# A change to a kernel

A Trainium2 kernel in Tile for eight cores. Each change is traced through the code before it is run; then its result is given, and at the end why.

## The inputs

From the reference program:

~~~python
D_MODEL = 1024
BATCH = 1
SEQ = 1024
DEPTH = 2
N_EVEN = (DEPTH + 1) // 2
N_ODD = DEPTH // 2
CHUNK = 128
EPS = 1e-6
F32 = jnp.float32
RET_HEADS = 4
RET_DK = 256
RET_DV = 256
RET_QK = RET_HEADS * RET_DK
RET_V = RET_HEADS * RET_DV
ROPE_BASE = 10000.0
SSD_INNER = D_MODEL
SSD_HEADDIM = 64
SSD_HEADS = SSD_INNER // SSD_HEADDIM
SSD_GROUPS = 2
SSD_HPG = SSD_HEADS // SSD_GROUPS
SSD_STATE = 128
SSD_CONV = 4
SSD_CONV_CH = SSD_INNER + 2 * SSD_GROUPS * SSD_STATE
IN_SIZES = (RET_QK, RET_QK, RET_V, RET_V, SSD_INNER, SSD_CONV_CH, SSD_HEADS)
IN_PROJ = sum(IN_SIZES)
MIX_WIDTH = RET_V + SSD_INNER
S5_GROUP = 16
S5_GROUPS = D_MODEL // S5_GROUP
S5_STATE = 64
D_FF = 4 * D_MODEL
kernel_name = "hybrid_retention_ssd_s5_trunk"
~~~

The reference program's inputs, by name, type and shape, before any split over the cores:

~~~text
x: bfloat16 [1, 1024, 1024]
pre_mix_norm: bfloat16 [2, 1024]
post_mix_norm: bfloat16 [2, 1024]
pre_mlp_norm: bfloat16 [2, 1024]
post_mlp_norm: bfloat16 [2, 1024]
w_in: bfloat16 [1, 1024, 6672]
conv_w: bfloat16 [1, 4, 1536]
conv_b: bfloat16 [1, 1536]
dt_bias: bfloat16 [1, 16]
a_log: bfloat16 [1, 16]
d_ssd: bfloat16 [1, 16]
ssd_norm: bfloat16 [1, 1024]
w_out: bfloat16 [1, 2048, 1024]
lam_re: bfloat16 [1, 64, 64]
lam_im: bfloat16 [1, 64, 64]
log_step: bfloat16 [1, 64]
b_re: bfloat16 [1, 64, 64, 16]
b_im: bfloat16 [1, 64, 64, 16]
c_re: bfloat16 [1, 64, 16, 64]
c_im: bfloat16 [1, 64, 16, 64]
d_s5: bfloat16 [1, 1024]
w_glu_a: bfloat16 [1, 1024, 1024]
w_glu_b: bfloat16 [1, 1024, 1024]
w_up: bfloat16 [2, 1024, 4096]
w_down: bfloat16 [2, 4096, 1024]
~~~

## The kernel

This version passes the check below. Parts that the changes do not touch are left out, as marked.

~~~python
import math
import numpy as np
import concourse.bass as bass
import concourse.tile as tile
from concourse import mybir
from concourse.masks import make_identity
from concourse.libnrt import PhysicalAddress, get_dma_mask_from_physical
from concourse.kernels.custom_comms.operand import DstId, remote_transfer
from concourse.kernels.custom_comms.mesh import tile_mesh_alltoall_device, tile_mesh_allgather_device
BF = mybir.dt.bfloat16
F32 = mybir.dt.float32
I32 = mybir.dt.int32
# ... lines 13 to 16 left out
EPS = 1e-6
TWO_PI = 2.0 * math.pi
MAGIC = 12582912.0
C1 = 6.28125
C2 = TWO_PI - 6.28125
# ... lines 22 to 35 left out
def _rotary_table():
    half = 128
    inv = 10000.0 ** (-np.arange(half, dtype=np.float64) / half)
    ang = np.arange(1024, dtype=np.float64)[:, None] * inv[None, :]
# ... lines 40 to 50 left out
def pair_send(tc, dst, src):
    with tc.collective(replica_groups=GROUPS, shared_outs=[dst], sems=2) as cc:
        passed = cc.remote_sem_update_broadcast(cc.sems[1]).ins
        for arm in tc.SwitchCoreId([mybir.EngineType.Pool], n=128):
            ps = arm.pa.phys
            pa = PhysicalAddress.from_phys(ps ^ 1)
            cc.remote_dma_fused([remote_transfer(dst_ids=[DstId(rid=pa.rid, pnc=pa.pnc)],
                                                 dma_engine_mask=get_dma_mask_from_physical(ps, ps ^ 1),
                                                 remote_sem=cc.sems[0].sem, src=src, dst=dst)])
        cc.wait_inc(cc.sems[0], 16, acquire=[dst])
        cc.wait_inc(cc.sems[1], passed.remote_sem_inc(), acquire=[dst])
def kernel(tc, ins, outs):
# ... lines 63 to 71 left out
    V, S, G, PE = nc.vector, nc.scalar, nc.gpsimd, nc.tensor
# ... lines 73 to 79 left out
    ):
        def ps_f32(name="mm"):
            return pp.tile([128, 512], F32, name=name, tag="mm")
        def ps_bf(name="tr"):
            return pp.tile([128, 1024], BF, name=name, tag="mm")
        def aux_f32():
            return paux.tile([128, 512], F32, name="aux", tag="aux")
        def aux_bf():
            return paux.tile([128, 1024], BF, name="auxb", tag="aux")
        pid = nc.sync.partition_id()
        xa = wp.tile([128, 1024], BF, name="xa")
# ... lines 91 to 99 left out
        S.dma_start(out=rows[0:16, :], in_=ins["pre_mix_norm"].rearrange("d (k p) -> (d k) p", p=128))
        S.dma_start(out=rows[16:32, :], in_=ins["pre_mlp_norm"].rearrange("d (k p) -> (d k) p", p=128))
        S.dma_start(out=rows[32:80, :], in_=ins["conv_w"][0].rearrange("t (k p) -> (t k) p", p=128))
        S.dma_start(out=rows[80:92, :], in_=ins["conv_b"].rearrange("a (k p) -> (a k) p", p=128))
        S.dma_start(out=rows[92:100, :], in_=ins["ssd_norm"].rearrange("a (k p) -> (a k) p", p=128))
        S.dma_start(out=rows[100:101, :], in_=ins["d_s5"][:, :])
        wdt = cp.tile([128, 8, 16], BF, name="wdt")
        win = ins["w_in"][0].rearrange("(k p) c -> p k c", p=128)
        G.dma_start(out=wdt[:], in_=win[:, :, 6656:6672])
        hp = cp.tile([128, 3, 16], BF, name="hp")
        G.dma_start(out=hp[:, 0, :], in_=ins["dt_bias"][0].partition_broadcast(128))
        G.dma_start(out=hp[:, 1, :], in_=ins["a_log"][0].partition_broadcast(128))
        G.dma_start(out=hp[:, 2, :], in_=ins["d_ssd"][0].partition_broadcast(128))
        dcol = cp.tile([128, 20], F32, name="dcol")
        G.dma_start(out=dcol[:], in_=dc_d[:, :])
# ... lines 115 to 126 left out
        lstep = cp.tile([128, 8], BF, name="lstep")
        b1 = cp.tile([128, 8, 16], BF, name="b1")
        b2 = cp.tile([128, 8, 16], BF, name="b2")
        bre = ins["b_re"][0].rearrange("g p c -> p g c")
        bim = ins["b_im"][0].rearrange("g p c -> p g c")
        cn1 = cp.tile([128, 128], BF, name="cn1")
        cn2 = cp.tile([128, 128], BF, name="cn2")
        cre = ins["c_re"][0].rearrange("g c p -> (g c) p")
        cim = ins["c_im"][0].rearrange("g c p -> (g c) p")
        wb = cp.tile([128, 4, 1024], BF, name="wb")
        def late_params():
            lam = wp.tile([16, 128], BF, name="lam", tag="kr")
            for half in range(2):
                sl = slice(64 * half, 64 * half + 64)
# ... lines 141 to 149 left out
            nc.sync.dma_start(out=cn2[:, 0:64], in_=cim)
            nc.sync.dma_start(out=cn2[:, 64:128], in_=cre)
            return lam
        for i in range(2):
            nc.sync.dma_start(out=wb[:, 2 * i, :], in_=ins["post_mix_norm"][i].partition_broadcast(128))
            nc.sync.dma_start(out=wb[:, 2 * i + 1, :], in_=ins["post_mlp_norm"][i].partition_broadcast(128))
        ident = cp.tile([128, 128], BF, name="ident")
        make_identity(nc, ident[:])
        tri = cp.tile([128, 128], BF, name="tri")
        G.memset(tri[:], 1.0)
        G.affine_select(out=tri[:], in_=tri[:], compare_op=ALU.is_ge, fill=0.0, base=0,
                        pattern=[[1, 128]], channel_multiplier=-1)
        ones = cp.tile([128, 128], BF, name="ones")
        G.memset(ones[:], 1.0)
        one_col = cp.tile([128, 1], F32, name="one_col")
        G.memset(one_col[:], 1.0)
        bdmask = cp.tile([128, 128], BF, name="bdmask")
        bd3 = bdmask[:].rearrange("p (g c) -> p g c", c=16)
        G.memset(bdmask[:], 1.0)
        G.affine_select(out=bd3, in_=bd3, compare_op=ALU.is_ge, fill=0.0, base=0,
                        pattern=[[-16, 8], [0, 16]], channel_multiplier=1)
        G.affine_select(out=bd3, in_=bd3, compare_op=ALU.is_ge, fill=0.0, base=15,
                        pattern=[[16, 8], [0, 16]], channel_multiplier=-1)
        parm = cp.tile([128, 2], F32, name="parm")
        V.tensor_reduce(out=parm[:, 0:1], in_=bdmask[:].rearrange("p (q r c) -> p r q c", r=2, c=16)[:, 0],
                        axis=mybir.AxisListType.XY, op=ALU.max)
        V.tensor_reduce(out=parm[:, 1:2], in_=bdmask[:].rearrange("p (q r c) -> p r q c", r=2, c=16)[:, 1],
                        axis=mybir.AxisListType.XY, op=ALU.max)
        sgn = cp.tile([128, 1], F32, name="sgn")
        G.memset(sgn[0:64, :], -1.0)
        G.memset(sgn[64:128, :], 1.0)
        cps = ps_bf()
        PE.transpose(cps[:, 0:128], rows[:], ident[:])
        cols = cp.tile([128, 128], F32, name="cols")
        V.tensor_copy(cols[:], cps[:, 0:128])
# ... lines 185 to 191 stand in the diff
            rsqrt_eps(r[:], ssq)
            return r
        def pre_norm(src, col0, dst, dst_off, name):
            junk = wp.tile([128, 1024], BF, name="junk")
            ssq = wp.tile([128, 1], F32, name=name + "_ssq")
            S.activation(out=junk[:], in_=src, func=ACT.Square, scale=1.0 / 32.0, accum_out=ssq[:])
            r = rstd_of(ssq[:], name + "_r")
            hn = wp.tile([128, 1024], BF, name="hn")
            V.tensor_scalar(out=hn[:], in0=src, scalar1=r[:], scalar2=None, op0=ALU.mult)
            tp = ps_bf()
            for k in range(8):
                PE.transpose(tp[:, k * 128:(k + 1) * 128], hn[:, k * 128:(k + 1) * 128], ident[:])
            V.tensor_tensor(out=dst[:, :, dst_off:dst_off + 128],
                            in0=tp[:].rearrange("p (k r) -> p k r", k=8),
                            in1=cols[:, col0:col0 + 8].unsqueeze(2).to_broadcast([128, 8, 128]), op=ALU.mult)
        hT = wp.tile([128, 8, 131], BF, name="hT")
        pre_norm(xa[:], 0, hT, 3, "n0")
        junkh = wp.tile([3, 1024], BF, name="junkh", tag="junk")
        ssqh = wp.tile([3, 1], F32, name="ssqh")
        S.activation(out=junkh[:], in_=xh[:], func=ACT.Square, scale=1.0 / 32.0, accum_out=ssqh[:])
        rh = rstd_of(ssqh[:], "rh", 3)
        V.tensor_tensor(out=rh[:], in0=rh[:], in1=hmask[:], op=ALU.mult)
        hnh = wp.tile([3, 1024], BF, name="hnh", tag="kr")
        V.tensor_scalar(out=hnh[:], in0=xh[:], scalar1=rh[:], scalar2=None, op0=ALU.mult)
        tph = ps_bf()
        for k in range(8):
            PE.transpose(tph[:, k * 4:k * 4 + 3], hnh[:, k * 128:(k + 1) * 128], ident[0:3, 0:3])
        V.tensor_tensor(out=hT[:, :, 0:3], in0=tph[:, 0:32].rearrange("p (k r) -> p k r", r=4)[:, :, 0:3],
                        in1=cols[:, 0:8].unsqueeze(2).to_broadcast([128, 8, 3]), op=ALU.mult)
        dps = ps_f32()
        for k in range(8):
            PE.matmul(dps[:, 0:16], hT[:, k, 3:131], wdt[:, k, :], start=k == 0, stop=k == 7)
# ... lines 224 to 226 left out
        S.activation(out=aneg[:], in_=hp[:, 1, :], func=ACT.Exp)
        V.tensor_tensor(out=dt[:], in0=dps[:, 0:16], in1=hp[:, 0, :], op=ALU.add)
        V.tensor_scalar(out=sp1[:], in0=dt[:], scalar1=-1.0, scalar2=None, op0=ALU.mult)
        V.tensor_tensor(out=sp1[:], in0=sp1[:], in1=dt[:], op=ALU.min)
        S.activation(out=sp1[:], in_=sp1[:], func=ACT.Exp)
        S.activation(out=sp1[:], in_=sp1[:], func=ACT.Ln, bias=one_col[:])
        V.scalar_tensor_tensor(out=dt[:], in0=dt[:], scalar=0.0, in1=sp1[:], op0=ALU.max, op1=ALU.add)
        dA = wp.tile([128, 16], F32, name="dA")
        V.scalar_tensor_tensor(out=dA[:], in0=dt[:], scalar=-1.0, in1=aneg[:], op0=ALU.mult, op1=ALU.mult)
        dAh = wp.tile([128, 2, 16], BF, name="dAh")
        V.tensor_copy(dAh[:, 0, :], dA[:])
        V.tensor_tensor(out=dAh[:, 1, :], in0=dA[:], in1=dAh[:, 0, :], op=ALU.subtract)
# ... lines 239 to 246 left out
        V.tensor_tensor(out=dst_[:], in0=cs[:, 16:32], in1=cs[:, 0:16], op=ALU.subtract)
        S.activation(out=dst_[:], in_=dst_[:], func=ACT.Exp)
        V.tensor_tensor(out=dst_[:], in0=dst_[:], in1=dt[:], op=ALU.mult)
        ecs = wp.tile([128, 32], F32, name="ecs")
        S.activation(out=ecs[:], in_=cs[:], func=ACT.Exp)
        seg = wp.tile([128, 16, 128], F32, name="seg")
# ... lines 253 to 263 left out
        Lm = wp.tile([128, 16, 128], BF, name="Lm")
        S.activation(out=Lm[:], in_=seg[:], func=ACT.Exp)
        dconv = cp.tile([128, 48, 128], BF, name="dconv")
# ... lines 267 to 271 left out
        xbcT = wp.tile([128, 12, 131], BF, name="xbcT")
# ... lines 273 to 278 left out
        xsr = wp.tile([128, 1280], BF, name="xsr")
# ... lines 280 to 303 left out
        V.tensor_tensor(out=X2[:], in0=xs4, in1=dst_[:].unsqueeze(2).to_broadcast([128, 16, 64]), op=ALU.mult)
        a1 = wp.tile([128, 8, 160], BF, name="a1")
        tdec = wp.tile([128, 2, 16], BF, name="tdec")
        V.tensor_copy(tdec[:, 0], ecs[:, 16:32])
        V.tensor_tensor(out=tdec[:, 1], in0=ecs[:, 16:32], in1=tdec[:, 0], op=ALU.subtract)
# ... lines 309 to 315 left out
        r1 = wp.tile([128, 8, 160], BF, name="r1")
        tile_mesh_alltoall_device(tc, r1[:], a1[:], replica_groups=GROUPS)
        G.tensor_tensor(out=X1[:], in0=xs4, in1=dt[:].unsqueeze(2).to_broadcast([128, 16, 64]), op=ALU.mult)
        G.tensor_tensor(out=X3[:], in0=xs4, in1=hp[:, 2, :].unsqueeze(2).to_broadcast([128, 16, 64]), op=ALU.mult)
# ... lines 320 to 342 left out
        tp = ps_bf()
# ... lines 344 to 355 left out
        a2 = wp.tile([128, 8, 256], BF, name="a2")
# ... lines 357 to 367 left out
        V.tensor_tensor(out=r1d[:], in0=r1[:, :, 128:144], in1=r1[:, :, 144:160], op=ALU.add)
# ... lines 369 to 377 left out
        s1 = wp.tile([128, 8, 128], BF, name="s1")
# ... lines 379 to 388 left out
        s2 = wp.tile([128, 8, 256], BF, name="s2")
# ... lines 390 to 397 left out
        V.tensor_tensor(out=sc[:], in0=sp[:].rearrange("p (h r) -> p h r", h=4), in1=rmask[:], op=ALU.mult)
# ... lines 399 to 402 left out
        V.tensor_tensor(out=cbm[:], in0=p[:, 0:256].rearrange("p (g r) -> p g r", g=2),
                        in1=tri[:].unsqueeze(1).to_broadcast([128, 2, 128]), op=ALU.mult)
# ... lines 405 to 415 left out
        w_o = [wblock(ins["w_out"][0][i * 512:(i + 1) * 512, :].rearrange("(k p) c -> p k c", p=128), 4, 1024)
               for i in range(4)]
        yT = wp.tile([128, 16, 128], BF, name="yT", tag="r2")
# ... lines 419 to 421 left out
        junk = wp.tile([128, 1024], BF, name="junk")
        s1v = s1[:].rearrange("p r (h q) -> p h r q", h=16)
        for g in range(2):
# ... lines 425 to 431 left out
            for hh in range(8):
                h = g * 8 + hh
                PE.matmul(pd[:, hh * 64:(hh + 1) * 64], Mm[:, h, :], X1[:, h, :], start=False, stop=hh == 7,
                          skip_group_check=True)
# ... lines 436 to 440 left out
            S.activation(out=junk[:, 0:512], in_=ys[:, g, :], func=ACT.Square, scale=512.0 ** -0.5,
                         accum_out=ssq2[:, g:g + 1])
# ... lines 443 to 445 left out
        tp = ps_bf()
        for k in range(8):
            PE.transpose(tp[:, k * 128:(k + 1) * 128], ysn[:, k // 4, (k % 4) * 128:(k % 4 + 1) * 128], ident[:])
        V.tensor_tensor(out=yT[:, 8:16, :], in0=tp[:].rearrange("p (k r) -> p k r", k=8),
                        in1=cols[:, 92:100].unsqueeze(2).to_broadcast([128, 8, 128]), op=ALU.mult)
# ... lines 451 to 455 left out
        for hp_ in range(2):
            p = ps_f32()
            for h2 in range(2):
                h = hp_ * 2 + h2
                o = p[:, h2 * 256:(h2 + 1) * 256]
                PE.matmul(o, sc[:, h, :], v[:, h * 256:(h + 1) * 256], start=True, stop=False)
                for half in range(2):
                    PE.matmul(o, qT[:, half, h, :],
                              s2[:, :, (h * 2 + half) * 32:(h * 2 + half + 1) * 32],
# ... lines 465 to 467 left out
            yps.append(p)
        V.tensor_tensor(out=rr[:], in0=mv[:, :, 1], in1=dcol[:, 12:16], op=ALU.mult)
        rsqrt_eps(rr[:], rr[:])
        V.tensor_tensor(out=rr[:], in0=rr[:], in1=dcol[:, 8:12], op=ALU.mult)
        for h in range(4):
            V.tensor_scalar(out=yr[:, h, :], in0=yps[h // 2][:, (h % 2) * 256:(h % 2 + 1) * 256],
                            scalar1=mv[:, h, 0:1], scalar2=rr[:, h:h + 1], op0=ALU.subtract, op1=ALU.mult)
        yrf = yr[:].rearrange("p h d -> p (h d)")
        V.tensor_tensor(out=yrf, in0=yrf, in1=zg[:, 1, :], op=ALU.mult)
        tp = ps_bf()
# ... lines 478 to 516 stand in the diff
                for n in range(4):
                    p = ps_f32()
                    for j in range(4):
                        for k in range(8):
                            PE.matmul(p[:, j * 128:(j + 1) * 128], ups[n][:, k, j * 128:(j + 1) * 128], h[:, k, :],
                                      start=k == 0, stop=k == 7)
                    rl = wp.tile([128, 512], BF, name=f"rl{n % 2}")
                    S.activation(out=rl[:], in_=p[:], func=ACT.Relu)
# ... lines 525 to 534 stand in the diff
            down_proj(f_pair, pacc_, True)
            part = wp.tile([128, 1024], BF, name="part")
            S.copy(part[:, 0:512], pacc_[0][:])
            V.tensor_copy(part[:, 512:1024], pacc_[1][:])
            part_in = wp.tile([128, 1024], BF, name="part_in")
# ... lines 540 to 703 stand in the diff
        tile_mesh_alltoall_device(tc, uT[:], hT3[:], replica_groups=GROUPS)
        uv = uT[:].rearrange("p r (j t) -> p t (r j)", t=8)
        PQ = wp.tile([128, 2, 8, 129], BF, name="PQ", tag="Mm")
        G.memset(PQ[:, :, :, 0:1], 0.0)
        pq_ = [ps_f32() for q in range(4)]
        for i in range(2):
            for r in range(2):
                for t in range(8):
                    for q in range(4):
                        c = (i * 2 + r) * 128
                        PE.matmul(pq_[q][:, c:c + 128], Wuv[32 * q:32 * q + 32, i, r, 7 - t, :],
                                  uv[32 * q:32 * q + 32, t, :], start=t == 0, stop=t == 7,
                                  tile_position=(32 * q, 0), skip_group_check=True)
        for hf in range(2):
            w1 = wp.tile([128, 4, 128], F32, name="w1", tag="b1o")
            w2 = wp.tile([128, 4, 128], F32, name="w2", tag="kT")
            for qq in range(2):
                q = hf * 2 + qq
                gs = slice(2 * q, 2 * q + 2)
                V.tensor_tensor(out=w1[:, 2 * qq:2 * qq + 2, :], in0=pq_[q][:, 0:256].rearrange("p (r j) -> p r j", r=2),
                                in1=cosT[:, gs, :], op=ALU.mult)
                V.tensor_tensor(out=w2[:, 2 * qq:2 * qq + 2, :], in0=pq_[q][:, 256:512].rearrange("p (r j) -> p r j", r=2),
                                in1=sinT[:, gs, :], op=ALU.mult)
            V.tensor_tensor(out=w1[:], in0=w1[:], in1=w2[:], op=ALU.add)
            z = wp.tile([128, 4, 128], BF, name="z")
            gs = slice(4 * hf, 4 * hf + 4)
            V.tensor_tensor_scan(out=z[:].rearrange("p q j -> p (q j)"), data0=dec[:, gs, :].rearrange("p q j -> p (q j)"),
                                 data1=w1[:].rearrange("p q j -> p (q j)"), initial=0.0, op0=ALU.mult, op1=ALU.add)
            V.tensor_tensor(out=PQ[:, 0, gs, 1:129], in0=z[:], in1=cosT[:, gs, :], op=ALU.mult)
            V.tensor_tensor(out=PQ[:, 1, gs, 1:129], in0=z[:], in1=sinT[:, gs, :], op=ALU.mult)
        y2 = wp.tile([128, 8, 128], BF, name="y2", tag="X2")
        y2v = y2[:].rearrange("p r (j t) -> p t (r j)", t=8)
        for hf in range(2):
            p = ps_f32()
            for tt in range(4):
                t = hf * 4 + tt
                o = p[:, tt * 128:(tt + 1) * 128]
                for tau in range(t + 1):
                    PE.matmul(o, KT[:, tau, :], uv[:, t - tau, :], start=(tt == 0 and tau == 0), stop=False,
                              skip_group_check=True)
            for tt in range(4):
                t = hf * 4 + tt
                for i in range(2):
                    for r in range(2):
                        for q in range(4):
                            PE.matmul(p[32 * q:32 * q + 32, tt * 128:(tt + 1) * 128], WO[:, i, t, q, r, :],
                                      PQ[:, i, 2 * q + r, 0:128], start=False, stop=(i == 1 and r == 1),
                                      tile_position=(0, 32 * q), skip_group_check=True)
            S.activation(out=y2v[:, hf * 4:hf * 4 + 4, :], in_=p[:].rearrange("p (t j) -> p t j", t=4),
# ... lines 753 to 757 left out
        m1 = wp.tile([128, 1024], F32, name="m1", tag="zg")
        for n in range(2):
            sl = slice(n * 512, (n + 1) * 512)
            wA = wblock(wga[:, :, sl], 8, 512)
            wB = wblock(wgb[:, :, sl], 8, 512)
            pa, pb = ps_f32(), ps_f32()
            for k in range(8):
                PE.matmul(pb[:], yG[:, k, :], wB[:, k, :], start=k == 0, stop=k == 7)
            for k in range(8):
                PE.matmul(pa[:], yG[:, k, :], wA[:, k, :], start=k == 0, stop=k == 7)
            sg = wp.tile([128, 512], F32, name=f"sg{n}", tag=f"pn{n}")
            S.activation(out=sg[:], in_=pb[:], func=ACT.Tanh, scale=0.5)
# ... lines 770 to 780 stand in the diff
            tile_mesh_allgather_device(tc, hg[:], ho[:, sl], "R p f -> S p R f", replica_groups=GROUPS)
            nc.sync.dma_start(out=out[0].rearrange("(r p) f -> p r f", p=128)[:, :, sl], in_=hg[:])
~~~

## The check

Each version is built for the chip and then run in the instruction-level simulator with its race detector on. The run must end, and the outputs must be finite and agree with the reference within bounds. A version can fail by a data race, a semaphore race, a deadlock, NaN or inf, wrong values, a read of memory that it has not written, or a refusal by the build. The simulator fills memory that was never written with NaN and refuses most reads of bytes that still belong to an earlier tile. Tile gives a tile its slot at its first write; tiles of one tag take their slots in the order in which the code first writes them, while other ready work may be reordered; a deadlock over slots is found when the kernel is built.

## Change 1, to the kernel above

~~~diff
--- before.py
+++ after.py
@@ -185,7 +185,7 @@
         mhalf = cp.tile([128, 4], F32, name="mhalf")
         G.memset(mhalf[:], -0.5)
         def rsqrt_eps(dst, src):
-            G.tensor_scalar(out=dst, in0=src, scalar1=EPS, scalar2=None, op0=ALU.add)
+            V.tensor_scalar(out=dst, in0=src, scalar1=EPS, scalar2=None, op0=ALU.add)
             G.tensor_tensor(out=dst, in0=dst, in1=mhalf[0:dst.shape[0], 0:dst.shape[1]], op=ALU.pow)
         def rstd_of(ssq, name, p=128):
             r = wp.tile([p, 1], F32, name=name)
@@ -478,39 +478,72 @@
         for k in range(8):
             PE.transpose(tp[:, k * 128:(k + 1) * 128], yrf[:, k * 128:(k + 1) * 128], ident[:])
         S.copy(yT[:, 0:8, :], tp[:].rearrange("p (k r) -> p k r", k=8))
-        def post_norm(banks, wi, res, dst, name):
+        def post_norm(banks, wi, res, name, hb=None, h32=None, eps=None):
             ssq = wp.tile([128, 2], F32, name=name + "_pssq")
+            fw = []
             for n in range(2):
+                sl = slice(n * 512, (n + 1) * 512)
                 junk = wp.tile([128, 512], BF, name="junkq")
                 S.activation(out=junk[:], in_=banks[n], func=ACT.Square, scale=1.0 / 32.0, accum_out=ssq[:, n:n + 1])
-            tot = wp.tile([128, 1], F32, name=name + "_ptot")
-            V.tensor_tensor(out=tot[:], in0=ssq[:, 0:1], in1=ssq[:, 1:2], op=ALU.add)
-            r = rstd_of(tot[:], name + "_pr")
+                t = wp.tile([128, 512], F32, name=f"pn{n}")
+                V.tensor_tensor(out=t[:], in0=banks[n], in1=wb[:, wi, sl], op=ALU.mult)
+                fw.append(t)
+            r = wp.tile([128, 1], F32, name=name + "_pr")
+            V.tensor_scalar(out=r[:], in0=ssq[:, 0:1], scalar1=ssq[:, 1:2], scalar2=EPS if eps is None else eps,
+                            op0=ALU.add, op1=ALU.add)
+            G.tensor_tensor(out=r[:], in0=r[:], in1=mhalf[:, 0:1], op=ALU.pow)
+            for dst in (hb, h32):
+                for n in range(2):
+                    sl = slice(n * 512, (n + 1) * 512)
+                    if dst is not None:
+                        V.scalar_tensor_tensor(out=dst[:, sl], in0=fw[n][:], scalar=r[:], in1=res[:, sl],
+                                               op0=ALU.mult, op1=ALU.add)
+        def to_channels(hb, col0, dst):
             for n in range(2):
-                sl = slice(n * 512, (n + 1) * 512)
-                t = wp.tile([128, 512], F32, name=f"pn{n}")
-                V.scalar_tensor_tensor(out=t[:], in0=banks[n], scalar=r[:], in1=wb[:, wi, sl], op0=ALU.mult, op1=ALU.mult)
-                V.tensor_tensor(out=dst[:, sl], in0=t[:], in1=res[:, sl], op=ALU.add)
+                tp = ps_bf()
+                for k in range(4):
+                    c = n * 512 + k * 128
+                    PE.transpose(tp[:, k * 128:(k + 1) * 128], hb[:, c:c + 128], ident[:])
+                if n == 0:
+                    V.tensor_tensor(out=dst[:, 0:4, :], in0=tp[:, 0:512].rearrange("p (k r) -> p k r", k=4),
+                                    in1=cols[:, col0:col0 + 4].unsqueeze(2).to_broadcast([128, 4, 128]), op=ALU.mult)
+                else:
+                    for k in range(4):
+                        S.activation(out=dst[:, 4 + k, :], in_=tp[:, k * 128:(k + 1) * 128], func=ACT.Copy,
+                                     scale=cols[:, col0 + 4 + k:col0 + 5 + k])
+        def scaled_eps(h32, name):
+            junk = wp.tile([128, 1024], BF, name="junk")
+            ssq = wp.tile([128, 1], F32, name=name + "_ssq")
+            S.activation(out=junk[:], in_=h32, func=ACT.Square, scale=1.0 / 32.0, accum_out=ssq[:])
+            e4 = wp.tile([128, 1], F32, name=name + "_e4")
+            V.tensor_scalar(out=e4[:], in0=ssq[:], scalar1=EPS, scalar2=None, op0=ALU.add)
+            V.scalar_tensor_tensor(out=e4[:], in0=e4[:], scalar=EPS, in1=e4[:], op0=ALU.mult, op1=ALU.mult)
+            return e4
         om = [pacc.tile([128, 512], F32, name=f"acc{n}") for n in range(2)]
         order = list(range(8, 16)) + list(range(8))
         w_oo = {}
-        for idx, k in enumerate(order):
+        for ks in (order[0:8], order[8:16]):
             for n in range(2):
-                PE.matmul(om[n][:], yT[:, k, :], w_o[k // 4][:, k % 4, n * 512:(n + 1) * 512],
-                          start=idx == 0, stop=idx == 15)
+                for k in ks:
+                    PE.matmul(om[n][:], yT[:, k, :], w_o[k // 4][:, k % 4, n * 512:(n + 1) * 512],
+                              start=k == order[0], stop=k == order[15])
         h1 = wp.tile([128, 1024], F32, name="h1", tag="h1")
-        post_norm([t[:] for t in om], 0, xa[:], h1[:], "pm0")
+        hb = wp.tile([128, 1024], BF, name="hb")
+        post_norm([t[:] for t in om], 0, xa[:], "pm0", hb=hb[:], h32=h1[:])
         def ffn_load(layer):
             up = ins["w_up"][layer].rearrange("(k p) f -> p k f", p=128)
             dn = ins["w_down"][layer].rearrange("(k p) c -> p k c", p=128)
             ups = [wblock(up[:, :, n * 512:(n + 1) * 512], 8, 512) for n in range(4)]
             dns = [wblock(dn[:, n * 4:(n + 1) * 4, :], 4, 1024) for n in range(4)]
             return ups, dns
-        def ffn(layer, hin, name, ups, dns):
+        def ffn(layer, hb, h32, name, ups, dns, meanwhile=None):
             hT2 = wp.tile([128, 8, 128], BF, name="hT2", tag="hT23")
             hTp = wp.tile([128, 8, 128], BF, name="hTp")
-            pre_norm(hin[:], 16 + 8 * layer, hT2, 0, name)
+            to_channels(hb, 16 + 8 * layer, hT2)
             pair_send(tc, hTp[:], hT2[:])
+            e4 = scaled_eps(h32, name)
+            if meanwhile is not None:
+                meanwhile()
             f_own = wp.tile([128, 16, 128], BF, name="f_own", tag="Mm")
             f_pair = wp.tile([128, 16, 128], BF, name="f_pair")
             def up_proj(h, dst):
@@ -525,10 +558,14 @@
                     V.tensor_tensor(out=dst[:, n * 4:(n + 1) * 4, :].rearrange("p a b -> p (a b)"), in0=rl[:],
                                     in1=rl[:], op=ALU.mult)
             def down_proj(f, acc, last):
-                for j in range(16):
-                    for m in range(2):
+                for m in range(2):
+                    for j in range(16):
                         PE.matmul(acc[m][:], f[:, j, :], dns[j // 4][:, j % 4, m * 512:(m + 1) * 512],
                                   start=j == 0, stop=last and j == 15)
+                        if not last and m == 1 and j == 11:
+                            add_pair(acc[0], 0)
+            def add_pair(acc, m):
+                PE.matmul(acc[:], ident[:], part_in[:, m * 512:(m + 1) * 512], start=False, stop=True)
             up_proj(hT2, f_own)
             up_proj(hTp, f_pair)
             pacc_ = [ps_f32() for m in range(2)]
@@ -540,164 +577,167 @@
             pair_send(tc, part_in[:], part[:])
             acc = [pacc.tile([128, 512], F32, name=f"acc{n}") for n in range(2)]
             down_proj(f_own, acc, False)
-            for m in range(2):
-                PE.matmul(acc[m][:], ident[:], part_in[:, m * 512:(m + 1) * 512], start=False, stop=True)
-            return [t[:] for t in acc]
+            add_pair(acc[1], 1)
+            return [t[:] for t in acc], e4
         lam = late_params()
         ffn0_w = ffn_load(0)
-        facc = ffn(0, h1, "f0", *ffn0_w)
+        s5 = {}
+        def s5_tables():
+            lp = aux_bf()
+            PE.transpose(lp[:, 0:16], lam[:], ident[0:16, 0:16])
+            lr = cp.tile([128, 8], F32, name="lr")
+            li = cp.tile([128, 8], F32, name="li")
+            V.tensor_scalar(out=lr[:], in0=lp[:, 0:8], scalar1=-1e-4, scalar2=None, op0=ALU.min)
+            V.tensor_copy(li[:], lp[:, 8:16])
+            delta = cp.tile([128, 8], F32, name="delta")
+            S.activation(out=delta[:], in_=lstep[:], func=ACT.Exp)
+            dr = cp.tile([128, 8], F32, name="dr")
+            th = cp.tile([128, 8], F32, name="th")
+            V.tensor_tensor(out=dr[:], in0=lr[:], in1=delta[:], op=ALU.mult)
+            V.tensor_tensor(out=th[:], in0=li[:], in1=delta[:], op=ALU.mult)
+            def reduce_angle(dst, src, shape, name):
+                n = cp.tile(shape, F32, name=name)
+                V.tensor_scalar(out=n[:], in0=src, scalar1=1.0 / TWO_PI, scalar2=MAGIC, op0=ALU.mult, op1=ALU.add)
+                V.tensor_scalar(out=n[:], in0=n[:], scalar1=MAGIC, scalar2=None, op0=ALU.subtract)
+                V.scalar_tensor_tensor(out=dst, in0=n[:], scalar=-C1, in1=src, op0=ALU.mult, op1=ALU.add)
+                V.scalar_tensor_tensor(out=dst, in0=n[:], scalar=-C2, in1=dst, op0=ALU.mult, op1=ALU.add)
+            reduce_angle(th[:], th[:], [128, 8], "rn0")
+            itau = cp.tile([128, 9], F32, name="itau")
+            G.iota(itau[:], pattern=[[1, 9]], base=0, channel_multiplier=0, allow_small_or_imprecise_dtypes=True)
+            ij = cp.tile([128, 128], F32, name="ij")
+            G.iota(ij[:], pattern=[[1, 128]], base=0, channel_multiplier=0, allow_small_or_imprecise_dtypes=True)
+            pang = cp.tile([128, 9, 8], F32, name="pang")
+            pmag = cp.tile([128, 9, 8], F32, name="pmag")
+            V.tensor_tensor(out=pang[:], in0=th[:].unsqueeze(1).to_broadcast([128, 9, 8]),
+                            in1=itau[:].unsqueeze(2).to_broadcast([128, 9, 8]), op=ALU.mult)
+            V.tensor_tensor(out=pmag[:], in0=dr[:].unsqueeze(1).to_broadcast([128, 9, 8]),
+                            in1=itau[:].unsqueeze(2).to_broadcast([128, 9, 8]), op=ALU.mult)
+            S.activation(out=pmag[:], in_=pmag[:], func=ACT.Exp)
+            thh = cp.tile([128, 8], F32, name="thh")
+            S.activation(out=thh[:], in_=dr[:], func=ACT.Tanh, scale=0.5)
+            phi = cp.tile([128, 8], F32, name="phi")
+            V.tensor_scalar(out=phi[:], in0=th[:], scalar1=8.0, scalar2=None, op0=ALU.mult)
+            reduce_angle(phi[:], phi[:], [128, 8], "rn1")
+            ang = wp.tile([128, 8, 128], F32, name="ang", tag="s2")
+            V.tensor_tensor(out=ang[:], in0=phi[:].unsqueeze(2).to_broadcast([128, 8, 128]),
+                            in1=ij[:].unsqueeze(1).to_broadcast([128, 8, 128]), op=ALU.mult)
+            SAFE = 3.1415925
+            def sincos(dst_c, dst_s, src, shape, name):
+                w = wp.tile(shape, F32, name=name, tag="Lm")
+                w2 = wp.tile(shape, F32, name=name + "2", tag="a2")
+                for dst, off in ((dst_s, 0.0), (dst_c, math.pi / 2)):
+                    V.tensor_scalar(out=w[:], in0=src, scalar1=1.0 / TWO_PI, scalar2=off / TWO_PI, op0=ALU.mult, op1=ALU.add)
+                    V.tensor_scalar(out=w2[:], in0=w[:], scalar1=MAGIC, scalar2=MAGIC, op0=ALU.add, op1=ALU.subtract)
+                    V.tensor_tensor(out=w[:], in0=w[:], in1=w2[:], op=ALU.subtract)
+                    V.tensor_scalar(out=w[:], in0=w[:], scalar1=0.5, scalar2=-0.5, op0=ALU.min, op1=ALU.max)
+                    S.activation(out=dst, in_=w[:], func=ACT.Sin, scale=2.0 * SAFE)
+            pc = cp.tile([128, 9, 8], F32, name="pc")
+            psn = cp.tile([128, 9, 8], F32, name="psn")
+            sincos(pc[:], psn[:], pang[:], [128, 9, 8], "sc0")
+            sh = cp.tile([128, 8], F32, name="sh")
+            S.activation(out=sh[:], in_=th[:], func=ACT.Sin, scale=0.5)
+            cosT = wp.tile([128, 8, 128], BF, name="cosT", tag="v")
+            sinT = wp.tile([128, 8, 128], BF, name="sinT", tag="a1")
+            sincos(cosT[:], sinT[:], ang[:], [128, 8, 128], "sc1")
+            pr = cp.tile([128, 9, 8], F32, name="pr")
+            pi = cp.tile([128, 9, 8], F32, name="pi")
+            V.tensor_tensor(out=pr[:], in0=pmag[:], in1=pc[:], op=ALU.mult)
+            V.tensor_tensor(out=pi[:], in0=pmag[:], in1=psn[:], op=ALU.mult)
+            nr = cp.tile([128, 8], F32, name="nr")
+            t8 = cp.tile([128, 8], F32, name="t8")
+            V.scalar_tensor_tensor(out=nr[:], in0=pmag[:, 1, :], scalar=1.0, in1=thh[:], op0=ALU.add, op1=ALU.mult)
+            V.tensor_tensor(out=t8[:], in0=sh[:], in1=sh[:], op=ALU.mult)
+            V.scalar_tensor_tensor(out=t8[:], in0=t8[:], scalar=-2.0, in1=pmag[:, 1, :], op0=ALU.mult, op1=ALU.mult)
+            V.tensor_tensor(out=nr[:], in0=nr[:], in1=t8[:], op=ALU.add)
+            ni = pi[:, 1, :]
+            den = cp.tile([128, 8], F32, name="den")
+            V.tensor_tensor(out=den[:], in0=lr[:], in1=lr[:], op=ALU.mult)
+            V.tensor_tensor(out=t8[:], in0=li[:], in1=li[:], op=ALU.mult)
+            V.tensor_tensor(out=den[:], in0=den[:], in1=t8[:], op=ALU.add)
+            V.reciprocal(den[:], den[:])
+            co = cp.tile([128, 2, 8], F32, name="co")
+            V.tensor_tensor(out=co[:, 0], in0=nr[:], in1=lr[:], op=ALU.mult)
+            V.tensor_tensor(out=t8[:], in0=ni, in1=li[:], op=ALU.mult)
+            V.tensor_tensor(out=co[:, 0], in0=co[:, 0], in1=t8[:], op=ALU.add)
+            V.tensor_tensor(out=co[:, 1], in0=ni, in1=lr[:], op=ALU.mult)
+            V.tensor_tensor(out=t8[:], in0=nr[:], in1=li[:], op=ALU.mult)
+            V.tensor_tensor(out=co[:, 1], in0=co[:, 1], in1=t8[:], op=ALU.subtract)
+            V.tensor_tensor(out=co[:], in0=co[:], in1=den[:].unsqueeze(1).to_broadcast([128, 2, 8]), op=ALU.mult)
+            cos_ = cp.tile([128, 2, 8], F32, name="cos_")
+            V.tensor_scalar(out=cos_[:], in0=co[:], scalar1=sgn[:], scalar2=None, op0=ALU.mult)
+            def bc16(ap):
+                return ap.unsqueeze(2).to_broadcast([128, 8, 16])
+            Xb = cp.tile([128, 8, 16], F32, name="Xb")
+            Yb = cp.tile([128, 8, 16], F32, name="Yb")
+            tb = cp.tile([128, 8, 16], F32, name="tb")
+            V.tensor_tensor(out=Xb[:], in0=b1[:], in1=bc16(co[:, 0]), op=ALU.mult)
+            V.tensor_tensor(out=tb[:], in0=b2[:], in1=bc16(cos_[:, 1]), op=ALU.mult)
+            V.tensor_tensor(out=Xb[:], in0=Xb[:], in1=tb[:], op=ALU.add)
+            V.tensor_tensor(out=Yb[:], in0=b2[:], in1=bc16(cos_[:, 0]), op=ALU.mult)
+            V.tensor_tensor(out=tb[:], in0=b1[:], in1=bc16(co[:, 1]), op=ALU.mult)
+            V.tensor_tensor(out=Yb[:], in0=Yb[:], in1=tb[:], op=ALU.subtract)
+            ctp = aux_bf()
+            PE.transpose(ctp[:, 0:128], cn1[:], ident[:])
+            PE.transpose(ctp[:, 128:256], cn2[:], ident[:])
+            Xc = cp.tile([128, 8, 16], F32, name="Xc")
+            Yc = cp.tile([128, 8, 16], F32, name="Yc")
+            V.tensor_scalar(out=Xc[:].rearrange("p g c -> p (g c)"), in0=ctp[:, 0:128], scalar1=sgn[:], scalar2=-1.0,
+                            op0=ALU.mult, op1=ALU.mult)
+            V.tensor_scalar(out=Yc[:].rearrange("p g c -> p (g c)"), in0=ctp[:, 128:256], scalar1=-1.0, scalar2=None,
+                            op0=ALU.mult)
+            pt1 = wp.tile([128, 9, 8, 16], F32, name="pt1", tag="Lm")
+            pt2 = wp.tile([128, 9, 8, 16], F32, name="pt2", tag="a2")
+            def poly(dst, A, B, t0, nt, sub):
+                sh4 = [128, nt, 8, 16]
+                eng = V
+                eng.tensor_tensor(out=pt1[:, 0:nt], in0=A[:].unsqueeze(1).to_broadcast(sh4),
+                                  in1=pr[:, t0:t0 + nt, :].unsqueeze(3).to_broadcast(sh4), op=ALU.mult)
+                eng.tensor_tensor(out=pt2[:, 0:nt], in0=B[:].unsqueeze(1).to_broadcast(sh4),
+                                  in1=pi[:, t0:t0 + nt, :].unsqueeze(3).to_broadcast(sh4), op=ALU.mult)
+                eng.tensor_tensor(out=dst, in0=pt1[:, 0:nt], in1=pt2[:, 0:nt], op=ALU.subtract if sub else ALU.add)
+            Wuv = wp.tile([128, 2, 2, 8, 128], BF, name="Wuv", tag="seg")
+            for i in range(2):
+                E = wp.tile([128, 8, 8, 16], BF, name="E", tag=("r1", "xbcT")[i])
+                if i == 0:
+                    poly(E[:], Xb, Yb, 0, 8, False)
+                else:
+                    Yn = cp.tile([128, 8, 16], F32, name="Yn")
+                    V.tensor_scalar(out=Yn[:], in0=Yb[:], scalar1=-1.0, scalar2=None, op0=ALU.mult)
+                    poly(E[:], Yn, Xb, 0, 8, False)
+                tp = aux_bf()
+                for t in range(8):
+                    PE.transpose(tp[:, t * 128:(t + 1) * 128], E[:, t].rearrange("p g c -> p (g c)"), ident[:])
+                for r in range(2):
+                    V.tensor_scalar(out=Wuv[:, i, r].rearrange("p t s -> p (t s)"), in0=tp[:], scalar1=parm[:, r:r + 1],
+                                    scalar2=None, op0=ALU.mult)
+            PF = wp.tile([128, 9, 8, 16], BF, name="PF", tag="xsr")
+            QF = wp.tile([128, 8, 8, 16], BF, name="QF", tag="s1")
+            poly(PF[:], Xc, Yc, 0, 9, False)
+            poly(QF[:], Yc, Xc, 1, 8, True)
+            Xbb = cp.tile([128, 128], BF, name="Xbb")
+            V.tensor_copy(Xbb[:], Xb[:].rearrange("p g c -> p (g c)"))
+            KT = wp.tile([128, 8, 128], BF, name="KT", tag="hT")
+            for i in range(2):
+                p = aux_f32()
+                PE.matmul(p[:], Xbb[:], PF[:, 4 * i:4 * i + 4].rearrange("p t g c -> p (t g c)"), start=True, stop=True)
+                V.tensor_tensor(out=KT[:, 4 * i:4 * i + 4, :], in0=p[:].rearrange("p (t c) -> p t c", t=4),
+                                in1=bdmask[:].unsqueeze(1).to_broadcast([128, 4, 128]), op=ALU.mult)
+            V.scalar_tensor_tensor(out=KT[:, 0, :], in0=ident[:], scalar=cols[:, 100:101], in1=KT[:, 0, :],
+                                   op0=ALU.mult, op1=ALU.add)
+            WO = cp.tile([128, 2, 8, 4, 2, 32], BF, name="WO", tag="dconv")
+            G.memset(WO[:], 0.0)
+            for i, F in ((0, PF[:, 1:9]), (1, QF[:])):
+                Fv = F.rearrange("p t (q r) c -> p t q r c", r=2)
+                for r in range(2):
+                    G.tensor_copy(WO[:, i, :, :, r, 16 * r:16 * r + 16], Fv[:, :, :, r, :])
+            dec = wp.tile([128, 8, 128], F32, name="dec", tag="s2")
+            V.tensor_copy(dec[:], pmag[:, 8, :].unsqueeze(2).to_broadcast([128, 8, 128]))
+            V.memset(dec[:, :, 0:1], 0.0)
+            s5.update(Wuv=Wuv, KT=KT, WO=WO, dec=dec, cosT=cosT, sinT=sinT)
+        facc, e4 = ffn(0, hb[:], h1[:], "f0", *ffn0_w, meanwhile=s5_tables)
         h2 = wp.tile([128, 1024], F32, name="h2")
-        post_norm(facc, 1, h1[:], h2[:], "pf0")
-        lp = aux_bf()
-        PE.transpose(lp[:, 0:16], lam[:], ident[0:16, 0:16])
-        lr = cp.tile([128, 8], F32, name="lr")
-        li = cp.tile([128, 8], F32, name="li")
-        V.tensor_scalar(out=lr[:], in0=lp[:, 0:8], scalar1=-1e-4, scalar2=None, op0=ALU.min)
-        V.tensor_copy(li[:], lp[:, 8:16])
-        delta = cp.tile([128, 8], F32, name="delta")
-        S.activation(out=delta[:], in_=lstep[:], func=ACT.Exp)
-        dr = cp.tile([128, 8], F32, name="dr")
-        th = cp.tile([128, 8], F32, name="th")
-        V.tensor_tensor(out=dr[:], in0=lr[:], in1=delta[:], op=ALU.mult)
-        V.tensor_tensor(out=th[:], in0=li[:], in1=delta[:], op=ALU.mult)
-        def reduce_angle(dst, src, shape, name):
-            n = cp.tile(shape, F32, name=name)
-            V.tensor_scalar(out=n[:], in0=src, scalar1=1.0 / TWO_PI, scalar2=MAGIC, op0=ALU.mult, op1=ALU.add)
-            V.tensor_scalar(out=n[:], in0=n[:], scalar1=MAGIC, scalar2=None, op0=ALU.subtract)
-            V.scalar_tensor_tensor(out=dst, in0=n[:], scalar=-C1, in1=src, op0=ALU.mult, op1=ALU.add)
-            V.scalar_tensor_tensor(out=dst, in0=n[:], scalar=-C2, in1=dst, op0=ALU.mult, op1=ALU.add)
-        reduce_angle(th[:], th[:], [128, 8], "rn0")
-        itau = cp.tile([128, 9], F32, name="itau")
-        G.iota(itau[:], pattern=[[1, 9]], base=0, channel_multiplier=0, allow_small_or_imprecise_dtypes=True)
-        ij = cp.tile([128, 128], F32, name="ij")
-        G.iota(ij[:], pattern=[[1, 128]], base=0, channel_multiplier=0, allow_small_or_imprecise_dtypes=True)
-        pang = cp.tile([128, 9, 8], F32, name="pang")
-        pmag = cp.tile([128, 9, 8], F32, name="pmag")
-        V.tensor_tensor(out=pang[:], in0=th[:].unsqueeze(1).to_broadcast([128, 9, 8]),
-                        in1=itau[:].unsqueeze(2).to_broadcast([128, 9, 8]), op=ALU.mult)
-        V.tensor_tensor(out=pmag[:], in0=dr[:].unsqueeze(1).to_broadcast([128, 9, 8]),
-                        in1=itau[:].unsqueeze(2).to_broadcast([128, 9, 8]), op=ALU.mult)
-        S.activation(out=pmag[:], in_=pmag[:], func=ACT.Exp)
-        thh = cp.tile([128, 8], F32, name="thh")
-        S.activation(out=thh[:], in_=dr[:], func=ACT.Tanh, scale=0.5)
-        phi = cp.tile([128, 8], F32, name="phi")
-        V.tensor_scalar(out=phi[:], in0=th[:], scalar1=8.0, scalar2=None, op0=ALU.mult)
-        reduce_angle(phi[:], phi[:], [128, 8], "rn1")
-        ang = wp.tile([128, 8, 128], F32, name="ang", tag="s2")
-        V.tensor_tensor(out=ang[:], in0=phi[:].unsqueeze(2).to_broadcast([128, 8, 128]),
-                        in1=ij[:].unsqueeze(1).to_broadcast([128, 8, 128]), op=ALU.mult)
-        SAFE = 3.1415925
-        def sincos(dst_c, dst_s, src, shape, name):
-            w = wp.tile(shape, F32, name=name, tag="Lm")
-            w2 = wp.tile(shape, F32, name=name + "2", tag="a2")
-            for dst, off in ((dst_s, 0.0), (dst_c, math.pi / 2)):
-                V.tensor_scalar(out=w[:], in0=src, scalar1=1.0 / TWO_PI, scalar2=off / TWO_PI, op0=ALU.mult, op1=ALU.add)
-                V.tensor_scalar(out=w2[:], in0=w[:], scalar1=MAGIC, scalar2=MAGIC, op0=ALU.add, op1=ALU.subtract)
-                V.tensor_tensor(out=w[:], in0=w[:], in1=w2[:], op=ALU.subtract)
-                V.tensor_scalar(out=w[:], in0=w[:], scalar1=0.5, scalar2=-0.5, op0=ALU.min, op1=ALU.max)
-                S.activation(out=dst, in_=w[:], func=ACT.Sin, scale=2.0 * SAFE)
-        pc = cp.tile([128, 9, 8], F32, name="pc")
-        psn = cp.tile([128, 9, 8], F32, name="psn")
-        sincos(pc[:], psn[:], pang[:], [128, 9, 8], "sc0")
-        sh = cp.tile([128, 8], F32, name="sh")
-        S.activation(out=sh[:], in_=th[:], func=ACT.Sin, scale=0.5)
-        cosT = wp.tile([128, 8, 128], BF, name="cosT", tag="v")
-        sinT = wp.tile([128, 8, 128], BF, name="sinT", tag="a1")
-        sincos(cosT[:], sinT[:], ang[:], [128, 8, 128], "sc1")
-        pr = cp.tile([128, 9, 8], F32, name="pr")
-        pi = cp.tile([128, 9, 8], F32, name="pi")
-        V.tensor_tensor(out=pr[:], in0=pmag[:], in1=pc[:], op=ALU.mult)
-        V.tensor_tensor(out=pi[:], in0=pmag[:], in1=psn[:], op=ALU.mult)
-        nr = cp.tile([128, 8], F32, name="nr")
-        t8 = cp.tile([128, 8], F32, name="t8")
-        V.scalar_tensor_tensor(out=nr[:], in0=pmag[:, 1, :], scalar=1.0, in1=thh[:], op0=ALU.add, op1=ALU.mult)
-        V.tensor_tensor(out=t8[:], in0=sh[:], in1=sh[:], op=ALU.mult)
-        V.scalar_tensor_tensor(out=t8[:], in0=t8[:], scalar=-2.0, in1=pmag[:, 1, :], op0=ALU.mult, op1=ALU.mult)
-        V.tensor_tensor(out=nr[:], in0=nr[:], in1=t8[:], op=ALU.add)
-        ni = pi[:, 1, :]
-        den = cp.tile([128, 8], F32, name="den")
-        V.tensor_tensor(out=den[:], in0=lr[:], in1=lr[:], op=ALU.mult)
-        V.tensor_tensor(out=t8[:], in0=li[:], in1=li[:], op=ALU.mult)
-        V.tensor_tensor(out=den[:], in0=den[:], in1=t8[:], op=ALU.add)
-        V.reciprocal(den[:], den[:])
-        co = cp.tile([128, 2, 8], F32, name="co")
-        V.tensor_tensor(out=co[:, 0], in0=nr[:], in1=lr[:], op=ALU.mult)
-        V.tensor_tensor(out=t8[:], in0=ni, in1=li[:], op=ALU.mult)
-        V.tensor_tensor(out=co[:, 0], in0=co[:, 0], in1=t8[:], op=ALU.add)
-        V.tensor_tensor(out=co[:, 1], in0=ni, in1=lr[:], op=ALU.mult)
-        V.tensor_tensor(out=t8[:], in0=nr[:], in1=li[:], op=ALU.mult)
-        V.tensor_tensor(out=co[:, 1], in0=co[:, 1], in1=t8[:], op=ALU.subtract)
-        V.tensor_tensor(out=co[:], in0=co[:], in1=den[:].unsqueeze(1).to_broadcast([128, 2, 8]), op=ALU.mult)
-        cos_ = cp.tile([128, 2, 8], F32, name="cos_")
-        V.tensor_scalar(out=cos_[:], in0=co[:], scalar1=sgn[:], scalar2=None, op0=ALU.mult)
-        def bc16(ap):
-            return ap.unsqueeze(2).to_broadcast([128, 8, 16])
-        Xb = cp.tile([128, 8, 16], F32, name="Xb")
-        Yb = cp.tile([128, 8, 16], F32, name="Yb")
-        tb = cp.tile([128, 8, 16], F32, name="tb")
-        V.tensor_tensor(out=Xb[:], in0=b1[:], in1=bc16(co[:, 0]), op=ALU.mult)
-        V.tensor_tensor(out=tb[:], in0=b2[:], in1=bc16(cos_[:, 1]), op=ALU.mult)
-        V.tensor_tensor(out=Xb[:], in0=Xb[:], in1=tb[:], op=ALU.add)
-        V.tensor_tensor(out=Yb[:], in0=b2[:], in1=bc16(cos_[:, 0]), op=ALU.mult)
-        V.tensor_tensor(out=tb[:], in0=b1[:], in1=bc16(co[:, 1]), op=ALU.mult)
-        V.tensor_tensor(out=Yb[:], in0=Yb[:], in1=tb[:], op=ALU.subtract)
-        ctp = aux_bf()
-        PE.transpose(ctp[:, 0:128], cn1[:], ident[:])
-        PE.transpose(ctp[:, 128:256], cn2[:], ident[:])
-        Xc = cp.tile([128, 8, 16], F32, name="Xc")
-        Yc = cp.tile([128, 8, 16], F32, name="Yc")
-        V.tensor_scalar(out=Xc[:].rearrange("p g c -> p (g c)"), in0=ctp[:, 0:128], scalar1=sgn[:], scalar2=-1.0,
-                        op0=ALU.mult, op1=ALU.mult)
-        V.tensor_scalar(out=Yc[:].rearrange("p g c -> p (g c)"), in0=ctp[:, 128:256], scalar1=-1.0, scalar2=None,
-                        op0=ALU.mult)
-        pt1 = wp.tile([128, 9, 8, 16], F32, name="pt1", tag="Lm")
-        pt2 = wp.tile([128, 9, 8, 16], F32, name="pt2", tag="a2")
-        def poly(dst, A, B, t0, nt, sub):
-            sh4 = [128, nt, 8, 16]
-            eng = V
-            eng.tensor_tensor(out=pt1[:, 0:nt], in0=A[:].unsqueeze(1).to_broadcast(sh4),
-                              in1=pr[:, t0:t0 + nt, :].unsqueeze(3).to_broadcast(sh4), op=ALU.mult)
-            eng.tensor_tensor(out=pt2[:, 0:nt], in0=B[:].unsqueeze(1).to_broadcast(sh4),
-                              in1=pi[:, t0:t0 + nt, :].unsqueeze(3).to_broadcast(sh4), op=ALU.mult)
-            eng.tensor_tensor(out=dst, in0=pt1[:, 0:nt], in1=pt2[:, 0:nt], op=ALU.subtract if sub else ALU.add)
-        Wuv = wp.tile([128, 2, 2, 8, 128], BF, name="Wuv", tag="seg")
-        for i in range(2):
-            E = wp.tile([128, 8, 8, 16], BF, name="E", tag="r1")
-            if i == 0:
-                poly(E[:], Xb, Yb, 0, 8, False)
-            else:
-                Yn = cp.tile([128, 8, 16], F32, name="Yn")
-                V.tensor_scalar(out=Yn[:], in0=Yb[:], scalar1=-1.0, scalar2=None, op0=ALU.mult)
-                poly(E[:], Yn, Xb, 0, 8, False)
-            tp = aux_bf()
-            for t in range(8):
-                PE.transpose(tp[:, t * 128:(t + 1) * 128], E[:, t].rearrange("p g c -> p (g c)"), ident[:])
-            for r in range(2):
-                V.tensor_scalar(out=Wuv[:, i, r].rearrange("p t s -> p (t s)"), in0=tp[:], scalar1=parm[:, r:r + 1],
-                                scalar2=None, op0=ALU.mult)
-        PF = wp.tile([128, 9, 8, 16], BF, name="PF", tag="xsr")
-        QF = wp.tile([128, 8, 8, 16], BF, name="QF", tag="s1")
-        poly(PF[:], Xc, Yc, 0, 9, False)
-        poly(QF[:], Yc, Xc, 1, 8, True)
-        Xbb = cp.tile([128, 128], BF, name="Xbb")
-        V.tensor_copy(Xbb[:], Xb[:].rearrange("p g c -> p (g c)"))
-        KT = wp.tile([128, 8, 128], BF, name="KT", tag="hT")
-        for i in range(2):
-            p = aux_f32()
-            PE.matmul(p[:], Xbb[:], PF[:, 4 * i:4 * i + 4].rearrange("p t g c -> p (t g c)"), start=True, stop=True)
-            V.tensor_tensor(out=KT[:, 4 * i:4 * i + 4, :], in0=p[:].rearrange("p (t c) -> p t c", t=4),
-                            in1=bdmask[:].unsqueeze(1).to_broadcast([128, 4, 128]), op=ALU.mult)
-        V.scalar_tensor_tensor(out=KT[:, 0, :], in0=ident[:], scalar=cols[:, 100:101], in1=KT[:, 0, :],
-                               op0=ALU.mult, op1=ALU.add)
-        WO = cp.tile([128, 2, 8, 4, 2, 32], BF, name="WO", tag="dconv")
-        G.memset(WO[:], 0.0)
-        for i, F in ((0, PF[:, 1:9]), (1, QF[:])):
-            Fv = F.rearrange("p t (q r) c -> p t q r c", r=2)
-            for r in range(2):
-                G.tensor_copy(WO[:, i, :, :, r, 16 * r:16 * r + 16], Fv[:, :, :, r, :])
-        dec = wp.tile([128, 8, 128], F32, name="dec", tag="s2")
-        V.tensor_copy(dec[:], pmag[:, 8, :].unsqueeze(2).to_broadcast([128, 8, 128]))
-        V.memset(dec[:, :, 0:1], 0.0)
+        post_norm(facc, 1, h1[:], "pf0", h32=h2[:], eps=e4[:])
+        Wuv, KT, WO, dec, cosT, sinT = (s5[k] for k in ("Wuv", "KT", "WO", "dec", "cosT", "sinT"))
         hT3 = wp.tile([128, 8, 128], BF, name="hT3", tag="hT23")
         pre_norm(h2[:], 8, hT3, 0, "n1")
         uT = wp.tile([128, 8, 128], BF, name="uT", tag="X1")
@@ -770,11 +810,12 @@
             V.tensor_scalar(out=sg[:], in0=sg[:], scalar1=1.0, scalar2=0.5, op0=ALU.add, op1=ALU.mult)
             V.tensor_tensor(out=m1[:, sl], in0=pa[:], in1=sg[:], op=ALU.mult)
         h3 = wp.tile([128, 1024], F32, name="h3", tag="h1")
-        post_norm([m1[:, 0:512], m1[:, 512:1024]], 2, h2[:], h3[:], "pm1")
+        hb = wp.tile([128, 1024], BF, name="hb")
+        post_norm([m1[:, 0:512], m1[:, 512:1024]], 2, h2[:], "pm1", hb=hb[:], h32=h3[:])
         ffn1_w = ffn_load(1)
-        facc = ffn(1, h3, "f1", *ffn1_w)
+        facc, e4 = ffn(1, hb[:], h3[:], "f1", *ffn1_w)
         ho = wp.tile([128, 1024], BF, name="ho", tag="hn")
-        post_norm(facc, 3, h3[:], ho[:], "pf1")
+        post_norm(facc, 3, h3[:], "pf1", hb=ho[:], eps=e4[:])
         for n in range(2):
             sl = slice(n * 512, (n + 1) * 512)
             hg = ring.tile([128, 8, 512], BF, name="w", tag="w")
~~~

### Trace

1. Hunks in order.
 - `rsqrt_eps`: the EPS add moves from GpSimd to VectorE.
 - `post_norm`: new signature. It multiplies by `wb` before the row scale is known (tags `pn0`, `pn1`) and writes up to two destinations.
 - `to_channels` and `scaled_eps` are new; the first uses two `mm` PSUM tiles.
 - The `om` loop is reordered, and a new `hb` tile [128,1024] BF appears.
 - `ffn` takes `hb`, `h32` and `meanwhile`, and returns `e4`.
 - `down_proj` has m outside, with `add_pair` placed inside it.
 - The S5 table code moves into `s5_tables`, which runs before `f_own`; the second `E` gets tag `xbcT`.
 - The tail uses the new signatures.

2. `rsqrt_eps`. Does VectorE accept these operands? `dst` and `src` are [p,1], [128,2] or [128,4] F32, with an immediate scalar. The pow on `G` then reads `dst`, and Tile puts a semaphore on that cross-engine dependency. Closed.

3. `post_norm` scalars. `V.tensor_scalar(out=r[:], in0=ssq[:, 0:1], scalar1=ssq[:, 1:2], scalar2=EPS if eps is None else eps` takes one F32 pointer plus an immediate, or two F32 pointers. The Trainium skill (VectorE: DVE Perf Modes) requires two pointer scalars to share a dtype; `e4` and `ssq` are both F32. The result is (s0+s1)+eps, which the pow with `mhalf[:, 0:1]` turns into the inverse root.

4. `post_norm` PSUM. For n=0, `S.activation(... in_=banks[n]` and then `V.tensor_tensor(out=t[:], in0=banks[n]` read one bank from two engines, and the old chain through `tot` no longer separates them. Could they meet? The skill page on PSUM says that even two reads of one bank and quadrant collide. Here both instructions name the same tile, and Tile's bank tracker serialises a same-bank pair of two engines within a tensor. So the reads are ordered. For `pm1` the banks are `m1` in SBUF, where the question does not arise.

5. `pn` slots. n=0 writes `pn0` and n=1 writes `pn1`; both stay live through the dst loop. That loop makes no further request for either tag, so one slot each suffices. In the second layer `sg0` and `sg1` hold these tags; their last readers are the `m1` products, which precede `pm1`. No cycle.

6. Who writes `hb` and `h1` before they are read? `for dst in (hb, h32)` covers columns 0:512 and 512:1024 of each. `pf0` passes only `h32=h2[:]`, `pf1` only `hb=ho[:]`, and both are guarded by `if dst is not None`. `pre_norm(h2[:], 8, hT3 ...)` reads the filled F32 tile. The second `hb` reuses the slot after `to_channels` has read the first.

7. `to_channels`. n=0: k=0..3, c=0..384, and `tp[:, 0:512]` goes through VectorE with `cols[:, col0:col0+4]` into `dst[:, 0:4]`. n=1: c=512..896, and ScalarE writes `dst[:, 4]` to `dst[:, 7]` with scale `col0+4` to `col0+7`. For layer 0, col0=16 and the columns are 16..23; for layer 1, 24..31. Both lie within the rows loaded from `pre_mlp_norm`. May `ACT.Copy` take a [128,1] scale? The ScalarE page states that the scale may be an immediate or a per-partition pointer, and no bias AP is passed. A builder check on Copy alone is not shown.

8. Values: `hT2` is now unnormalised, so does the row factor return? Let ρ = (ms+EPS)^-1/2. relu followed by square is homogeneous of degree 2, so the true FFN row is ρ² times the new row y. The post norm of ρ²y is y·(mean y² + EPS/ρ⁴)^-1/2, and EPS/ρ⁴ = EPS(ms+EPS)². `scaled_eps` gives `ssq` = Σ(x/32)² = Σx²/1024 = ms, then (e4·EPS)·e4. These agree. The weight `wb` multiplies only after the statistic, which reads `banks[n]`. The partner's part, added by the identity matmul, belongs to the same token rows and carries the same ρ². BF16 rounding is relative, so the missing scale does not worsen it.

9. `om`. The first half k=8..15 runs for n=0 and then n=1, and afterwards k=0..7 for each. Start at k=8 and stop at k=7 each occur once per bank. The two open groups sit in two `pacc` tiles, which are different banks, so no start clears the other group.

10. `down_proj`. `f_pair` with `last` True: each bank gets j=0..15, start at 0, stop at 15, and no `add_pair`. `f_own`: bank 0 gets j=0..15 without stop; then m=1, after j=11, `add_pair(acc[0], 0)` closes bank 0; j=12..15 go on, and `add_pair(acc[1], 1)` closes bank 1. `part_in` is bound and received by `pair_send` before this call. Could PE waiting mid-loop block the peer? The peer's `part` comes from its `f_pair` pass, which precedes its own wait, so the wait is met. The four `dns` blocks were already needed by both calls, so the ring order gains no hold.

11. `s5_tables` slots. Its tags are `s2`, `Lm`, `a2`, `v`, `a1`, `seg`, `r1`, `xbcT`, `xsr`, `s1`, `hT`, plus `dconv` in `cp`. `Wuv`, `KT`, `dec`, `cosT` and `sinT` now live through ffn 0. Does ffn 0 ask for any of their tags? It asks for `hT23`, `hTp`, `Mm`, `f_pair`, `rl0/1`, `part`, `part_in`, `junk`, and afterwards `junkq`, `pn0/1`, `hn`. None coincide. `PQ` takes `Mm` after `f_own` is finished. Earlier holders such as `s2`, `v` and `s1` are last read in the printed attention and SSD code before `om`; holders in omitted lines also precede it. `dec` takes `s2` after `ang`, last read by `sc1`.

12. The second `E` needs 8·8·16·2 = 2048 bytes; `xbcT` holds 12·131·2 = 3144, so the tag does not grow. `hb` adds 2 KiB per partition per slot; the total cannot be formed from the printed lines.

13. Names and Pool order. `lam = late_params()` precedes the call. The six names read later come back through `s5.update`. Omitted lines around 753 could use others; not guessed. Pool work in the tables (iotas, the `WO` memset and copies) depends on VectorE products and not on the second send, so neither that send nor the first waits in a ring. Aux PSUM tiles keep their old sequence.

14. Weighing: no certain fault appears. The riskiest new access is the ScalarE and VectorE pair of reads on one PSUM bank, closed by Tile's tracker because both name one tile. What remains is a builder check on Copy with a scale pointer and the unsummed space. The version is expected to pass.

Verdict before the run: it passes the check (chance of passing: 86 in 100).

### Result

The version passed the check.

## Why change 1 passed

A near version was refused by the build:

~~~text
ValueError: I-207: Engine Pool is invalid for TensorScalarPtr instruction. Must be DVE. A scalar_tensor_tensor runs only on the Vector engine (DVE), and the compiler refuses the program. Use nc.vector.scalar_tensor_tensor
~~~

From that version to this one (the hunks that bear on the fault; 6 others are left out):

~~~diff
--- before.py
+++ after.py
@@ -186,6 +186,6 @@
         G.memset(mhalf[:], -0.5)
         def rsqrt_eps(dst, src):
-            G.scalar_tensor_tensor(out=dst, in0=src, scalar=EPS, in1=mhalf[0:dst.shape[0], 0:dst.shape[1]],
-                                   op0=ALU.add, op1=ALU.pow)
+            V.tensor_scalar(out=dst, in0=src, scalar1=EPS, scalar2=None, op0=ALU.add)
+            G.tensor_tensor(out=dst, in0=dst, in1=mhalf[0:dst.shape[0], 0:dst.shape[1]], op=ALU.pow)
         def rstd_of(ssq, name, p=128):
             r = wp.tile([p, 1], F32, name=name)
@@ -487,17 +487,10 @@
                 S.activation(out=junk[:], in_=banks[n], func=ACT.Square, scale=1.0 / 32.0, accum_out=ssq[:, n:n + 1])
                 t = wp.tile([128, 512], F32, name=f"pn{n}")
-                if r24 is None:
-                    V.tensor_tensor(out=t[:], in0=banks[n], in1=wb[:, wi, sl], op=ALU.mult)
-                else:
-                    V.scalar_tensor_tensor(out=t[:], in0=banks[n], scalar=r24[:, 0:1], in1=wb[:, wi, sl],
-                                           op0=ALU.mult, op1=ALU.mult)
+                V.tensor_tensor(out=t[:], in0=banks[n], in1=wb[:, wi, sl], op=ALU.mult)
                 fw.append(t)
-            tot = wp.tile([128, 1], F32, name=name + "_ptot")
-            if r24 is None:
-                V.tensor_tensor(out=tot[:], in0=ssq[:, 0:1], in1=ssq[:, 1:2], op=ALU.add)
-            else:
-                V.scalar_tensor_tensor(out=tot[:], in0=ssq[:, 0:1], scalar=ssq[:, 1:2], in1=r24[:, 1:2],
-                                       op0=ALU.add, op1=ALU.mult)
-            r = rstd_of(tot[:], name + "_pr")
+            r = wp.tile([128, 1], F32, name=name + "_pr")
+            V.tensor_scalar(out=r[:], in0=ssq[:, 0:1], scalar1=ssq[:, 1:2], scalar2=EPS if eps is None else eps,
+                            op0=ALU.add, op1=ALU.add)
+            G.tensor_tensor(out=r[:], in0=r[:], in1=mhalf[:, 0:1], op=ALU.pow)
             for dst in (hb, h32):
                 for n in range(2):
@@ -519,13 +512,12 @@
                         S.activation(out=dst[:, 4 + k, :], in_=tp[:, k * 128:(k + 1) * 128], func=ACT.Copy,
                                      scale=cols[:, col0 + 4 + k:col0 + 5 + k])
-        def rstd24(h32, name):
+        def scaled_eps(h32, name):
             junk = wp.tile([128, 1024], BF, name="junk")
             ssq = wp.tile([128, 1], F32, name=name + "_ssq")
             S.activation(out=junk[:], in_=h32, func=ACT.Square, scale=1.0 / 32.0, accum_out=ssq[:])
-            r24 = wp.tile([128, 2], F32, name=name + "_r24")
-            V.tensor_scalar(out=r24[:, 0:1], in0=ssq[:], scalar1=EPS, scalar2=None, op0=ALU.add)
-            V.reciprocal(r24[:, 0:1], r24[:, 0:1])
-            V.tensor_tensor(out=r24[:, 1:2], in0=r24[:, 0:1], in1=r24[:, 0:1], op=ALU.mult)
-            return r24
+            e4 = wp.tile([128, 1], F32, name=name + "_e4")
+            V.tensor_scalar(out=e4[:], in0=ssq[:], scalar1=EPS, scalar2=None, op0=ALU.add)
+            V.scalar_tensor_tensor(out=e4[:], in0=e4[:], scalar=EPS, in1=e4[:], op0=ALU.mult, op1=ALU.mult)
+            return e4
         om = [pacc.tile([128, 512], F32, name=f"acc{n}") for n in range(2)]
         order = list(range(8, 16)) + list(range(8))
~~~

The easiest place to break was engine legality in the inverse root. In the near version `rsqrt_eps` fused the add and the power as `G.scalar_tensor_tensor(out=dst, in0=src, scalar=EPS, ...)`, and the message refuses that instruction on Pool: a `scalar_tensor_tensor` runs only on the Vector engine. That rule comes from the message. Here the work is split: `V.tensor_scalar(... scalar1=EPS, ... op0=ALU.add)` followed by `G.tensor_tensor(out=dst, in0=dst, in1=mhalf[...], op=ALU.pow)`. The Pool half is the instruction the earlier passing kernel already used, and Tile orders the two engines through `dst`.

The same form appears in `post_norm`: the sum and epsilon on `V`, the power on `G`. In `scaled_eps` the one new three-operand product is `V.scalar_tensor_tensor`, the engine the message names.

The values hold because relu followed by square is homogeneous of degree 2. Leaving out the row factor ρ before the feed-forward turns the later epsilon into EPS/ρ⁴ = EPS(ms+EPS)², which `e4` forms up to float32 rounding.

On a chip. No chip run of this version is shown, and a pass in the simulator leaves that open.

The trace in hindsight. The forecast was right. Step 8 decided the values, and its algebra holds on recount; steps 4, 9 and 10 closed the bank and accumulation risks. Step 2 found the VectorE add legal but never named the Pool restriction that refused the near version. At least two statements are false. Step 10 says that `part_in` is received by `pair_send` before the `f_own` call: `cc.wait_inc` with `acquire=[dst]` holds no engine, and later accesses to that buffer, here the two `add_pair` matmuls, wait for the count. Another is in step 13: "Pool work in the tables (iotas, the `WO` memset and copies) depends on VectorE products". Only the copies do; the two iotas and `G.memset(WO[:], 0.0)` read no VectorE result. The pass settles, for the build, two open doubts: `ACT.Copy` with a [128,1] scale, and the unsummed space. Step 11 rested partly on left-out lines for earlier holders of tags, and for `s1` it was wrong to say printed, since only the view `s1v` is printed and not its reads; step 13 left lines around 753 open.

To carry over. When a change fuses or moves small arithmetic between engines, check for each instruction that its form exists on that engine: here `scalar_tensor_tensor` is refused on Pool, while `tensor_tensor` with `pow` is accepted there.
